# A change to a kernel

A Trainium2 kernel in raw Bass. Each change is traced through the code before it is run; then its result is given, and at the end why.

## The inputs

From the reference program:

~~~python
D_MODEL = 1024
BATCH = 1
SEQ = 512
DEPTH = 1
DEC_BATCH = 1
DEC_SEQ = 64
PAST_LEN = 128
CHUNK = 64
D_MIX = D_MODEL
D_A = D_MIX // 2
DK_A = 128
DV_A = 128
H_A = D_A // DV_A
A_CONV = 4
D_B = D_MIX // 4
B_BLOCKS = 4
B_BW = D_B // B_BLOCKS
B_CONV = 4
RG_C = 8.0
D_C = D_MIX - D_A - D_B
H_C = 4
DK_C = D_C // H_C
DV_C = D_C // H_C
N_MEM = 256
MEM_HEADS = 4
MEM_HEAD_DIM = D_MODEL // MEM_HEADS
D_FF = 2816
FFN_CONV = 3
RMS_EPS = 1e-6
IN_SIZES = (3 * D_A, D_A, H_A, H_A, D_B, D_B, H_C * DK_C, H_C * DK_C, D_C, D_C)
N_IN = sum(IN_SIZES)
kernel_name = "hybrid_gdn_rglru_hgrn2_stream_step"
~~~

The reference program's inputs, by name, type and shape:

~~~text
x_prompt: float32 [1, 512, 1024]
x_sample: float32 [1, 64, 1024]
cache_mem_k: float32 [1, 1, 256, 4, 256]
cache_mem_v: float32 [1, 1, 256, 4, 256]
state_a_conv: float32 [1, 1, 3, 1536]
state_a_S: float32 [1, 1, 4, 128, 128]
state_b_conv: float32 [1, 1, 3, 256]
state_b_h: float32 [1, 1, 256]
state_c_S: float32 [1, 1, 4, 64, 64]
state_ffn_conv: float32 [1, 1, 2, 5632]
mem_prompt: float32 [1, 256, 1024]
norm_mix: float32 [1, 1024]
w_in: float32 [1, 1024, 3592]
a_conv_w: float32 [1, 4, 1536]
a_A_log: float32 [1, 4]
a_dt_bias: float32 [1, 4]
a_norm: float32 [1, 128]
b_conv_w: float32 [1, 4, 256]
b_conv_b: float32 [1, 256]
b_w_r: float32 [1, 4, 64, 64]
b_b_r: float32 [1, 256]
b_w_i: float32 [1, 4, 64, 64]
b_b_i: float32 [1, 256]
b_lambda: float32 [1, 256]
c_lb_logits: float32 [1, 256]
c_norm: float32 [1, 64]
w_out: float32 [1, 1024, 1024]
norm_attn: float32 [1, 1024]
norm_mem: float32 [1, 1024]
w_q: float32 [1, 1024, 1024]
w_k: float32 [1, 1024, 1024]
w_v: float32 [1, 1024, 1024]
w_o: float32 [1, 1024, 1024]
norm_ffn: float32 [1, 1024]
w_up: float32 [1, 1024, 5632]
ffn_conv_w: float32 [1, 3, 5632]
ffn_conv_b: float32 [1, 5632]
w_down: float32 [1, 2816, 1024]
norm_final: float32 [1024]
~~~

## The kernel

This version passes the check below. Parts that the changes do not touch are left out, as marked.

~~~python
from contextlib import ExitStack
import concourse.bass as bass
from concourse import mybir
F32 = mybir.dt.float32
F32R = mybir.dt.float32r
U32 = mybir.dt.uint32
ALU = mybir.AluOpType
ACT = mybir.ActivationFunctionType
AX_X = mybir.AxisListType.X
P = 128
D = 1024
KC = D // P
# ... lines 13 to 25 left out
TILES = 5
LEVELS = 7
class Steps:
    def __init__(self, sem, rounds):
        self.sem, self.value, self.made = sem, {}, 0
        for r, names in rounds:
            for name in names:
                assert (r, name) not in self.value
                self.value[(r, name)] = len(self.value) + 1
    def at(self, r, name):
        return self.sem, self.value[(r, name)]
    def did(self, r, name):
        self.made += 1
        assert self.value[(r, name)] == self.made, (r, name)
        return self.sem, 1
# ... lines 41 to 53 left out
    for kind in ("b_x", "b_gate", "c_q", "c_f", "c_i"):
# ... lines 55 to 63 left out
OUTS = outputs_of_products()
G_OF = {o: g for g, o in enumerate(OUTS)}
# ... lines 66 to 77 left out
PAIR = {}
for _g, (_kind, _i) in enumerate(OUTS):
    PAIR[_g] = 0 if _kind in ("z", "c_g") else _g % 2 if _g < G_OF[("w_out", 0)] else (_g - G_OF[("w_out", 0)]) % 2
PREV = {g: max([x for x in range(g) if PAIR[x] == PAIR[g]], default=None) for g in PAIR}
# ... lines 82 to 86 left out
def hg_phases(c):
# ... lines 88 to 90 left out
    return out + ["kd", "kdt", "o", "ss", "on"]
def schedule():
# ... lines 93 to 97 left out
    def upto(kind, i):
        n = G_OF[(kind, i)] + 1
        part = [x for x in prod if x < n]
        del prod[:len(part)]
        return [y for g in part for y in parts(g) + [("post", g)]]
    def with_norm(s, kind):
        got = upto(kind, 0)
# ... lines 105 to 123 stand in the diff
    seq = [(c, ph) for c in range(TILES) for ph in gdn_phases(c)]
    hg = [(c, ph) for c in range(TILES) for ph in hg_phases(c)]
    lag = 1
    total, h, f = len(seq) + lag, 0, 0
    for i in range(total):
        for p, at in ((0, i), (2, 0), (1, i - lag)):
# ... lines 130 to 137 left out
            if 0 <= at < len(seq):
                c, ph = seq[at]
                if ph == "o" and c:
                    out.append(("gdn", c - 1, p, "oz"))
                out.append(("gdn", c, p, ph))
                if ph == f"T{levels_of(c) - 1}" and c < TILES - 1:
                    out.append(("gdn", c + 1, p, "diag"))
                if at == len(seq) - 1:
                    out += [("gdn", c, p, "oz")] + ([("mo", 0), ("mo", 1)] + wo[2:4] if p == 0 else [])
            if f < len(fill) and f * FILL_STEPS < (2 * i + p + 1) * len(fill):
                out.append(fill[f])
                f += 1
    out += [("hg", TILES - 1, "oz"), ("mo", 6), ("mo", 7)] + wo[4:6] + [("mo", 2), ("mo", 3)] + wo[6:8] + [("mix_out",)]
# ... lines 151 to 160 stand in the diff
            out += [("kt", i - 4)]
    out += [("norm", 1)]
    for i in range(8):
        got, h = upto("w_q", i), (i - 2) // 2
        if i == 1:
            got = [("kt", j) for j in range(4, 8)] + got
        if i >= 2:
            a, b = [[("s", "exp"), ("norm",)], [("pt",), ("pv",)]][i % 2]
            got = got[:2] + [("att", h, x) for x in a] + got[2:6] + [("att", h, x) for x in b] + got[6:]
# ... lines 170 to 176 stand in the diff
    out += [("split", 2, i) for i in range(8)] + with_norm(2, "up_gate")
    out += upto("up_val", NF - 1)
    for i in range(8):
        out += upto("down", i) + [("y", i - 1)] * (i > 0) + [("square", 3, i), ("y_weights", i)] + [("ends",)] * (i == 1)
# ... lines 181 to 186 left out
def build(nc, x_prompt, x_sample, cache_mem_k, cache_mem_v, state_a_conv, state_a_S, state_b_conv, state_b_h, state_c_S,
# ... lines 188 to 193 left out
    with ctx:
        def sb(name, shape, dt=F32, into=ctx):
            return into.enter_context(nc.sbuf_tensor("t_" + name, shape, dt))
        def sem(name):
            return ctx.enter_context(nc.semaphore(name))
# ... lines 199 to 240 left out
        hK = sb("hK", [P, 2, P], into=mix_ctx)
# ... lines 242 to 246 left out
        hQ, att = (xbT[:].rearrange("p a b -> p (a b)")[:, i * 512:(i + 1) * 512].rearrange("p (a b i) -> p a b i", a=2, b=2)
# ... lines 248 to 273 left out
        tail_f = sb("tail_f", [P, 2, 2, 44], into=ffn_ctx)
        ffn_ctx.close()
        pg = [ctx.enter_context(nc.psum_tensor(f"pg{i}", [P, 2, 512], F32)) for i in range(2)]
        pm = ctx.enter_context(nc.psum_tensor("pm", [P, 4, 512], F32))
        A, B, C, DD = (pm[:, i, :] for i in range(4))
# ... lines 279 to 284 stand in the diff
        def Tp(i, p):
            return heads(tmp[:, i, :])[:, 2 * p:2 * p + 2, :]
        def heads(ap):
            return ap.rearrange("p (h i) -> p h i", h=HEADS)
        def cols(v, n):
# ... lines 290 to 304 left out
        w_high = sem("w_high")
        w_low = sem("w_low")
        slot_done = sem("slot_done")
        SCHED = schedule()
        names = {
# ... lines 310 to 318 stand in the diff
        }
        order = {}
        for key, rounds in names.items():
            order[key] = Steps(sem(key), rounds)
        start_pe, start_dve, start_act, feed_act, feed_dve, norm_pe, norm_act = (order[k] for k in (
            "start_pe", "start_dve", "start_act", "feed_act", "feed_dve", "norm_pe", "norm_act"))
        def post_dve_names(kind, i):
            taps = [f"tap{j}" for j in range(CONV.get(kind, 0))]
            return ((["zero"] if (kind, i) == ("up_gate", 0) else []) + ["evac"] + (["state", "tail"] if kind in CONV else []) + taps + (["prod"] if kind == "up_val" else []))
        post_dve = Steps(sem("post_dve"), [(g, post_dve_names(*OUTS[g])) for g in range(len(OUTS))])
        post_act = Steps(sem("post_act"), [(g, {"qkv": ["silu"], "c_q": ["silu"], "b_gate": ["gelu"], "up_gate": ["silu"],
                                                "up_val": ["hi"], "z": ["silu"], "c_g": ["silu"], "c_f": ["sig"]}.get(OUTS[g][0], [])) for g in range(len(OUTS))])
        post_pool = Steps(sem("post_pool"), [(G_OF[("up_val", f)], ["lo"]) for f in range(NF)])
        gate_pe = Steps(sem("gate_pe"), [(0, ["turn", "gl"])])
        gate_dve = Steps(sem("gate_dve"), [(0, ["clear", "rows", "rows4", "arg", "pos", "neg", "g0", "g", "gc", "gl", "kd", "be"])])
        gate_act = Steps(sem("gate_act"), [(0, ["beta", "eA", "exp", "ln", "egc", "ekd"])])
# ... lines 335 to 337 left out
        rg_act = Steps(sem("rg_act"), [(0, ["exp", "ln"])] + [(1 + i, ["r", "i"]) for i in range(2)] + [
            (4 + i, ["a", "th"]) for i in range(2)] + [(6, ["mult"])])
        l2_pe = Steps(sem("l2_pe"), [(i, ["ss"]) for i in range(8)])
        l2_act = Steps(sem("l2_act"), [x for i in range(1, 12) for x in [(i - 3, ["ln"])] * (0 <= i - 3 < 8) + [(i - 1, ["sq"])] * (i - 1 < 8)] + [
# ... lines 342 to 351 left out
        gdn_act = [Steps(sem(f"gdn_act{p}"), [(c, ["gbe", "PT", "egb", "X0"] + per_level(c, "T", "T") + [
            "vn", "o", "osq", "ln", "exp"]) for c in range(TILES)]) for p in range(2)]
# ... lines 354 to 359 left out
        hg_dve = Steps(sem("hg_dve"), [(c, ["q0", "dk1", "dq1"] + [
            x for l in range(1, levels_of(c) + 1) for x in [f"qa{l}", f"qb{l}", f"att{l - 1}"] + (
                [f"dk{l + 1}", f"dq{l + 1}"] if l < levels_of(c) else [f"att{l}"])] + [
            "S00", "S10", "S01", "S11", "on"]) for c in range(TILES)])
        hg_act = Steps(sem("hg_act"), [(c, ["v0", "v1"] + [f"E{l}" for l in range(1, levels_of(c) + 1)] + [
            "ek0", "ek1", "eq", "eb", "kdt", "o", "osq", "ln", "exp"]) for c in range(TILES)])
        hg_pool = Steps(sem("hg_pool"), [(c, ["k0"] + [f"k{l}" for l in range(1, levels_of(c) + 1)] + ["kd", "qe"]) for c in range(TILES)])
        mo_pe = Steps(sem("mo_pe"), [(0, ["st"])])
# ... lines 368 to 374 stand in the diff
        at_pe = Steps(sem("at_pe"), [(h, ["s", "t", "pv"]) for h in range(HEADS)])
        at_dve = Steps(sem("at_dve"), [(0, ["clear"])] + [(h, ["max", "max4", "nmax", "rec", "norm", "norm4", "o0", "o1", "os"])
                                                         for h in range(HEADS)])
        at_act = Steps(sem("at_act"), [(h, [f"exp{c}" for c in range(TILES)] + ["pt0", "pt1", "pts"]) for h in range(HEADS)])
        ho_act = Steps(sem("ho_act"), [(j, ["hi"]) for j in range(8)])
        ho_dve = Steps(sem("ho_dve"), [(j, ["lo"]) for j in range(8)])
        y_dve = Steps(sem("y_dve"), [(k, ["w"]) for k in range(KC)] + [(KC, [f"y{c}" for c in (0, 2, 4)])])
        y_pe = Steps(sem("y_pe"), [(k, ["t"]) for k in range(KC)])
        y_act = Steps(sem("y_act"), [(k, ["y", "y4"]) for k in range(KC)] + [(KC, ["ln", "exp", "y1", "y3"])])
# ... lines 384 to 387 left out
        G_WOUT, G_WK, G_WQ, G_WO, G_UP, G_DOWN = (G_OF[(k, 0)] for k in ("w_out", "w_k", "w_q", "w_o", "up_gate", "down"))
        G_LAST_IN = G_WOUT - 1
# ... lines 390 to 408 left out
        def _(sp):
# ... lines 410 to 431 left out
            for n in range(len(SLOTS)):
# ... lines 433 to 445 left out
                if OUTS[g] == ("w_q", 0):
                    sp.wait_ge(*mem_pe.at(KC - 1, "t"))
                    sp.wait_ge(*mem_act.at(0, "sq1"))
# ... lines 449 to 456 left out
        def _(pe):
            def mm(out, lhsT, rhs, start=True, stop=True):
                return pe.matmul(out, lhsT, rhs, start=start, stop=stop)
            def part(g, n, k):
                kind, i = OUTS[g]
                ps = pg[PAIR[g]]
# ... lines 463 to 465 left out
                if begins:
                    if PREV[g] is None:
                        pe.wait_ge(*start_dve.at(0, "mix"))
                    else:
                        pe.wait_ge(*post_dve.at(PREV[g], "evac"))
                    if g == G_WK:
                        pe.wait_ge(*mem_dve.at(KC - 1, "lo"))
# ... lines 473 to 478 stand in the diff
                    pe.wait_ge(w_low, n + 1)
                if kind in ("w_k", "w_v"):
                    wh, wl = (w[:, n % HL, :].rearrange("p (k n) -> p k n", k=4) for w in (WH, WL))
                    for t in range(2):
                        o = ps[:, t, 0:N_MEM]
                        mh, ml = (m[:, 4 * j + k, t * P:(t + 1) * P] for m in (memH, memL))
                        mm(o, mh, wh[:, k, :], begins, False)
                        mm(o, mh, wl[:, k, :], False, False)
                        q = mm(o, ml, wh[:, k, :], False, ends)
                else:
                    wh, wl = (w[:, n % HL, :].rearrange("p (k n) -> p k n", k=KC) for w in (WH, WL))
                    xh, xl = (FH, FL) if kind == "down" else (XH, XL)
                    kk = OUT_ORDER[k] if g == G_WOUT else 8 * j + k
                    if g in (0, G_UP):
                        pe.wait_ge(*feed_dve.at(0 if g == 0 else 2, f"lo{k}"))
                    if g == G_WOUT:
                        pe.wait_ge(*mo_dve.at(kk, "lo"))
                    if g in (G_WO, G_WO + 1):
                        pe.wait_ge(*ho_dve.at(k, "lo"))
                    if g == G_DOWN:
                        pe.wait_ge(*post_pool.at(G_OF[("up_val", kk)], "lo"))
# ... lines 500 to 504 left out
            def norm(s):
                pe.wait_ge(*feed_dve.at(s, f"ns{KC - 1}"))
# ... lines 507 to 518 left out
            def start():
                pe.wait_ge(const_ready, EARLY_CONSTS)
                pe.wait_ge(mix_loaded, 16)
                pe.transpose(pg[1][:, 0, 0:KC], par_nat[0:KC, 0, :], ident[0:KC, 0:KC]).then_inc(*start_pe.did(0, "mix"))
# ... lines 523 to 533 left out
            def params():
# ... lines 535 to 541 left out
                mm(A[:, 0:8], ones[0:1, :], row8[0:1, :]).then_inc(*start_pe.did(0, "row8"))
            def gate_rows(part):
                if part == 0:
                    pe.wait_ge(*post_dve.at(0, "evac"))
# ... lines 546 to 550 left out
                if part == 2:
                    pe.wait_ge(*gate_dve.at(0, "g"))
                    mm(DD[:, 0:TILES * 4], upto_m[:], gv[:, 1, 0:TILES * 4])
                    mm(DD[:, 32:48], ones[:], gv[:, 1, 0:16])
                    mm(DD[:, 48:52], ones[0:SAMPLE, :], gv[0:SAMPLE, 1, 16:20]).then_inc(*gate_pe.did(0, "gl"))
            def l2(i):
# ... lines 557 to 563 stand in the diff
                q.then_inc(*l2_pe.did(i, "ss"))
            def rg(i):
                if i > 1:
                    return
                pe.wait_ge(*post_dve.at(G_OF[("b_x", i)], "tap3"))
# ... lines 569 to 571 left out
                else:
                    pe.wait_ge(*l2_act.at(7, "ln"))
                for gate in range(2):
                    for h in range(2):
                        q = mm(pm[:, 2 * gate + h, 0:HALF], wr_bd[:, gate, i, :], xbT[:, i, h * HALF:(h + 1) * HALF])
                q.then_inc(*rg_pe.did(i, "gates"))
            def gdn(c, p, ph):
# ... lines 579 to 583 left out
                def each(out, lhs, rhs):
                    for h in range(2):
                        q = mm(out(h), lhs(h), rhs(h))
                    return q
                S = heads(Sa[:, 1 if c == TILES - 1 else 0, :])[:, 2 * p:2 * p + 2, :]
                qT_, kT_ = (qkvT[:, 4 * x + 2 * p:4 * x + 2 * p + 2, t0:t0 + n] for x in range(2))
                Pb, Qb = PAIR_BANKS[p]
                if ph == "rows":
                    if c == 0:
                        pe.wait_ge(*l2_dve.at(7, "n"))
# ... lines 594 to 600 stand in the diff
                    for x in range(2):
                        for h in range(2):
                            q = pe.transpose(half_of(Pb, x)[0:n, h, :], qkvT[:, 4 * (1 + x) + 2 * p + h, t0:t0 + n], ident[:])
                    q.then_inc(*did(c, "rows"))
                    pe.wait_ge(*pool_.at(c, "db"))
                    for x in range(2):
                        for h in range(2):
                            q = mm(half_of(Qb, x)[:, h, 0:n], ones[0:n, :], half_of(SQ[:, p, :], x)[0:n, h, 0:n])
# ... lines 609 to 653 left out
                elif ph == "ss":
                    pe.wait_ge(*act_.at(c, "osq"))
                    mm(half_of(level_banks(p, last)[0], 1)[:, :, 0:n], ones[:], T(0)[:, :, 0:n]).then_inc(*did(c, "ss"))
            def hg(c, ph):
                n, t0 = tile_len(c), tile_at(c)
                d4 = DD.rearrange("p (a b i) -> p a b i", a=2, b=2)
                d2 = DD[:, 0:256].rearrange("p (a i) -> p a i", a=2)
                if ph == "v":
                    pe.wait_ge(*post_dve.at(G_OF[("c_i", 1)], "evac"))
                    if c == 0:
                        pe.wait_ge(*rg_act.at(2, "i"))
                    else:
                        pe.wait_ge(*hg_act.at(c - 1, "ln"))
                    for i in range(2):
                        q = pe.transpose(d2[0:n, i, :], cvT[:, i, t0:t0 + n], ident[:])
                    q.then_inc(*hg_pe.did(c, "v"))
                elif ph[0] == "a":
# ... lines 671 to 682 stand in the diff
                    pe.wait_ge(*hg_dve.at(c, f"att{levels_of(c)}"))
                    for i in range(2):
                        q = pe.transpose(d2[0:n, i, :], hK[:, i, 0:n], ident[:])
                    q.then_inc(*hg_pe.did(c, "kd"))
                elif ph == "o":
# ... lines 688 to 692 left out
                    for i in range(2):
                        mm(d4[:, 0, i, 0:n], Sx[:, i, :], hE[:, i, 0:n], True, False)
                        mm(d4[:, 0, i, 0:n], vpad[0:n, i, 0, :], att[0:n, i, 0, 0:n], False, False)
                        q = mm(d4[:, 0, i, 0:n], vpad[0:n, i, 1, :], att[0:n, i, 1, 0:n], False, True)
# ... lines 697 to 701 left out
                elif ph == "ss":
                    pe.wait_ge(*hg_dve.at(c, "S11"))
                    pe.wait_ge(*hg_act.at(c, "osq"))
                    mm(d4[:, 0, :, 0:n], half_ones[:], hE[:, :, 0:n]).then_inc(*hg_pe.did(c, "ss"))
            def mix_out():
                pe.wait_ge(*gdn_dve[0].at(TILES - 1, "S"))
                pe.wait_ge(*gdn_act[0].at(TILES - 1, "ln"))
# ... lines 709 to 711 left out
            def mem(k):
                pe.wait_ge(mem_loaded, 16)
                if k >= 2:
                    pe.wait_ge(*mem_dve.at(k - 2, "lo"))
                else:
                    pe.wait_ge(*gdn_act[1].at(TILES - 1, "ln"))
                    pe.wait_ge(*gdn_dve[1].at(TILES - 1, "S"))
                    pe.wait_ge(*hg_act.at(TILES - 1, "ln"))
# ... lines 720 to 722 left out
            def kt(j):
                src = Kn if j < 4 else nat
                if j == 0:
                    pe.wait_ge(*post_dve.at(G_OF[("w_k", 3)], "evac"))
                    pe.wait_ge(*mem_dve.at(KC - 1, "lo"))
                    pe.wait_ge(*mo_act.at(8, "st"))
                if j == 4:
                    pe.wait_ge(cache_loaded, 16)
                    pe.wait_ge(*norm_act.at(1, "ln"))
# ... lines 732 to 738 left out
            def attention(h, ph):
                if ph == "s":
                    pe.wait_ge(*post_dve.at(G_OF[("w_q", 2 * h + 1)], "evac"))
# ... lines 742 to 780 left out
            def ends():
                pe.wait_ge(*norm_act.at(2, "ln"))
# ... lines 783 to 785 left out
            def finish():
                pe.wait_ge(*feed_dve.at(3, f"ns{KC - 1}"))
# ... lines 788 to 798 left out
        def _(v):
# ... lines 800 to 806 left out
            def start():
                v.wait_ge(*start_pe.at(0, "mix"))
                v.tensor_copy(par[:, 0:KC], pg[1][:, 0, 0:KC]).then_inc(*start_dve.did(0, "mix"))
# ... lines 810 to 812 left out
            def params():
# ... lines 814 to 821 left out
            def square(s, k):
                if k:
                    v.wait_ge(*feed_act.at(s, f"sq{k}"))
                    settle(feed_dve)
                    v.tensor_tensor(NS[:], NS[:], SQ[:, k % 2, :], ALU.add).then_inc(*feed_dve.did(s, f"ns{k}"))
            def split(s, k):
                name = ("mix", "attn", "ffn")[s]
                v.wait_ge(*feed_act.at(s, f"hi{k}"))
                v.scalar_tensor_tensor(XL[:, k, :], xT[:, k, :], col(name, k), XH[:, k, :].bitcast(F32), ALU.mult,
                                       ALU.subtract).then_inc(*feed_dve.did(s, f"lo{k}"))
# ... lines 832 to 839 left out
            def post(g):
# ... lines 841 to 843 left out
            def evacuate(g):
                kind, i = OUTS[g]
                ps = pg[PAIR[g]]
                if (kind, i) == ("up_gate", 0):
                    v.wait_ge(*at_pe.at(3, "pv"))
                    v.memset(pre_f[:, 0, 0:PRE], 0.0).then_inc(*post_dve.did(g, "zero"))
                v.wait_ge(slot_done, LAST_SLOT[g] + 1)
                if kind in ("w_out", "w_o", "down"):
                    if kind == "down":
                        pass
                    v.tensor_tensor(halves(xT[:, i, :]), ps[:, :, 0:HALF], halves(xT[:, i, :]), ALU.add)\
                        .then_inc(*post_dve.did(g, "evac"))
                    return
                if kind in ("w_k", "w_v"):
                    v.wait_ge(*mem_act.at(0, "exp"))
# ... lines 859 to 861 left out
                    q.then_inc(*post_dve.did(g, "evac"))
                    return
                v.wait_ge(*norm_act.at(0 if g < G_WOUT else 1 if kind == "w_q" else 2, "exp"))
                if kind == "gates":
                    v.tensor_tensor(halves(gT[:]), ps[0:8, :, 0:HALF], Rh[0:8], ALU.mult).then_inc(*post_dve.did(g, "evac"))
                    return
                if kind not in CONV:
                    to = {"z": zT, "b_gate": gateT, "c_q": cqT, "c_f": ckT, "c_i": cvT, "c_g": cgT, "w_q": qT}[kind]
                    v.tensor_tensor(halves(to[:, i, :]), ps[:, :, 0:HALF], Rh, ALU.mult).then_inc(*post_dve.did(g, "evac"))
# ... lines 871 to 875 left out
                v.tensor_tensor(halves(pre[:, PRE:PRE + TOK]), ps[:, :, 0:HALF], Rh, ALU.mult).then_inc(*post_dve.did(g, "evac"))
# ... lines 877 to 880 left out
                v.tensor_copy(pre[:, PRE + S0 - taps + 1:PRE + S0], past).then_inc(*post_dve.did(g, "state"))
# ... lines 882 to 889 left out
                q.then_inc(*post_dve.did(g, "tail"))
# ... lines 891 to 894 left out
                if kind == "up_val" and i:
                    v.wait_ge(*post_pool.at(g - 2, "lo"))
# ... lines 897 to 899 left out
                if bias is None:
                    v.tensor_scalar(acc, pre[:, off:off + TOK], w0, None, ALU.mult).then_inc(*post_dve.did(g, "tap0"))
                else:
                    v.tensor_scalar(acc, pre[:, off:off + TOK], w0, bias, ALU.mult, ALU.add).then_inc(*post_dve.did(g, "tap0"))
                for j in range(1, taps):
                    settle(post_dve)
                    v.scalar_tensor_tensor(acc, pre[:, off + j:off + j + TOK], par[:, wcol[j]:wcol[j] + 1], acc, ALU.mult,
                                           ALU.add).then_inc(*post_dve.did(g, f"tap{j}"))
                if kind == "up_val":
                    v.wait_ge(*post_act.at(g - 1, "silu"))
                    settle(post_dve)
                    v.tensor_tensor(fv[:], fg[:], fv[:], ALU.mult).then_inc(*post_dve.did(g, "prod"))
            def gv_(r):
                return gv[:, r, 0:TILES * HEADS]
            def gate_rows(part):
# ... lines 915 to 927 left out
                if part == 1:
                    v.wait_ge(*gate_act.at(0, "ln"))
# ... lines 930 to 934 left out
                if part == 2:
                    v.wait_ge(*gate_pe.at(0, "gl"))
                    v.tensor_copy(gv_(2), DD[:, 0:TILES * HEADS]).then_inc(*gate_dve.did(0, "gc"))
                    v.tensor_copy(gv_(5), DD[:, 32:32 + TILES * HEADS]).then_inc(*gate_dve.did(0, "gl"))
# ... lines 939 to 949 left out
            def rg(part):
                if part == 0:
# ... lines 952 to 954 left out
                    v.wait_ge(*rg_act.at(0, "ln"))
# ... lines 956 to 987 left out
            def hg_prep():
# ... lines 989 to 999 left out
                v.memset(hQ, 0.0).then_inc(*hgp_dve.did(0, "q"))
# ... lines 1001 to 1013 left out
            def gdn(c, p, ph):
# ... lines 1015 to 1066 left out
                elif ph == "o":
                    S = heads(Sa[:, 1 if c == TILES - 1 else 0, :])[:, 2 * p:2 * p + 2, :]
# ... lines 1069 to 1073 left out
                elif ph == "on":
                    o = qkvT[:, 2 * p:2 * p + 2, t0:t0 + n]
                    v.wait_ge(*act_.at(c, "exp"))
                    v.scalar_tensor_tensor(o, o, col("a_norm"), T(6)[:, :, 0:n], ALU.mult, ALU.mult).then_inc(*did("on"))
                elif ph == "oz":
                    o = qkvT[:, 2 * p:2 * p + 2, t0:t0 + n]
                    v.wait_ge(*gdn_dve[p].at(c, "on"))
                    v.wait_ge(*post_act.at(G_OF[("z", 2 * p + 1)], "silu"))
                    v.tensor_tensor(o, o, zT[:, 2 * p:2 * p + 2, t0:t0 + n], ALU.mult).then_inc(*gdn_oz[p].did(c, "oz"))
            def hg(c, ph):
# ... lines 1084 to 1090 stand in the diff
                def exponents(l):
                    s = 1 << (l - 1)
                    bb, E = parts(cbT[:, :, t0:t0 + n], s), parts(hE[:, :, 0:n], s)
                    ref = bb[:, :, :, 0, s - 1:s].to_broadcast([P, 2, n // (2 * s), s])
                    if l > 1:
                        v.wait_ge(*hg_pool.at(c, f"k{l - 1}"))
                    settle(hg_dve)
                    v.tensor_tensor(E[:, :, :, 0, :], ref, bb[:, :, :, 0, :], ALU.subtract).then_inc(*D_(f"dk{l}"))
                    v.tensor_tensor(E[:, :, :, 1, :], bb[:, :, :, 1, :], ref, ALU.subtract).then_inc(*D_(f"dq{l}"))
# ... lines 1100 to 1105 stand in the diff
                        v.tensor_tensor(aq, dq, over(ident[0:n, 0:n], HEADS), ALU.mult).then_inc(*D_("att0"))
                if ph == "v":
                    if c:
                        v.wait_ge(*hg_pe.at(c - 1, "S"))
# ... lines 1110 to 1113 left out
                    for par_ in range(2):
                        r = slice(64 * par_, 64 * par_ + 64)
                        q = v.tensor_copy(hQ[r, :, par_, 0:n], cqT[r, :, t0:t0 + n])
# ... lines 1117 to 1141 left out
                elif ph == "on":
                    o = cqT[:, :, t0:t0 + n]
                    v.wait_ge(*hg_act.at(c, "exp"))
                    v.scalar_tensor_tensor(o, o, col("c_norm"), hE[:, :, 0:n], ALU.mult, ALU.mult).then_inc(*D_("on"))
                elif ph == "oz":
                    o = cqT[:, :, t0:t0 + n]
                    v.wait_ge(*hg_dve.at(c, "on"))
# ... lines 1149 to 1152 left out
            def mo(j):
                v.wait_ge(*mo_act.at(j, "hi"))
                v.tensor_tensor(XL[:, j, :], mixed(j), XH[:, j, :].bitcast(F32), ALU.subtract).then_inc(*mo_dve.did(j, "lo"))
            def mem(k):
                v.wait_ge(*mem_act.at(1 + k, "hi"))
                v.scalar_tensor_tensor(memL[:, k, :], pm[:, 2 + k % 2, 0:N_MEM], col("mem", k), memH[:, k, :].bitcast(F32),
                                       ALU.mult, ALU.subtract).then_inc(*mem_dve.did(k, "lo"))
            def attention(h, ph):
# ... lines 1161 to 1170 left out
                elif ph == "norm":
                    v.wait_ge(*at_act.at(h, f"exp{TILES - 1}"))
                    v.reciprocal(rec, total).then_inc(*at_dve.did(h, "rec"))
                    settle(at_dve)
                    v.tensor_tensor(prob[:, 0:4, :], prob[:, 0:4, :], cols(rec[:, 0:4], N_MEM), ALU.mult).then_inc(*at_dve.did(h, "norm"))
                    v.tensor_scalar(prob[0:SAMPLE, 4, :], prob[0:SAMPLE, 4, :], rec[0:SAMPLE, 4:5], None, ALU.mult)\
                        .then_inc(*at_dve.did(h, "norm4"))
                elif ph == "pv":
                    v.wait_ge(*at_pe.at(h, "pv"))
                    for d in range(2):
                        v.tensor_copy(qT[:, 2 * h + d, 0:PROMPT], (B, DD)[d]).then_inc(*at_dve.did(h, f"o{d}"))
                    v.tensor_copy(qT[:, 2 * h:2 * h + 2, S0:TOK], C[:, 256:256 + 2 * SAMPLE].rearrange("p (d t) -> p d t", d=2))\
                        .then_inc(*at_dve.did(h, "os"))
            def heads_out(j):
                v.wait_ge(*ho_act.at(j, "hi"))
                v.tensor_tensor(XL[:, j, :], qT[:, j, :], XH[:, j, :].bitcast(F32), ALU.subtract).then_inc(*ho_dve.did(j, "lo"))
            def y_weights(k):
                v.wait_ge(*feed_act.at(3, f"sq{k}"))
# ... lines 1189 to 1193 left out
            def finish():
                v.wait_ge(*y_act.at(KC, "exp"))
# ... lines 1196 to 1205 left out
        def _(act):
# ... lines 1207 to 1228 left out
            def square(s, k):
                if s:
                    act.wait_ge(*post_dve.at((G_WOUT, G_WO, G_DOWN)[s - 1] + k, "evac"))
                if k == 0:
                    if s:
                        act.wait_ge(*norm_pe.at(s - 1, "ss"))
                    f(NS[:], xT[:, k, :], ACT.Square).then_inc(*feed_act.did(s, f"sq{k}"))
                else:
                    if k >= 2:
                        act.wait_ge(*feed_dve.at(s, f"ns{k - 1}" if k == 2 else f"ns{k - 2}"))
                    f(SQ[:, k % 2, :], xT[:, k, :], ACT.Square).then_inc(*feed_act.did(s, f"sq{k}"))
            def split(s, k):
# ... lines 1241 to 1250 left out
                f(XH[:, k, :], xT[:, k, :], ACT.Identity, scale=col(("mix", "attn", "ffn")[s], k)).then_inc(*feed_act.did(s, f"hi{k}"))
            def norm(s):
# ... lines 1253 to 1255 left out
                if s:
                    act.wait_ge(*post_dve.at((0, G_WOUT, G_WO)[s] - 1, "evac"))
                f(R[:].rearrange("p (h t) -> p h t", h=2), pm[:, 0:2, 0:HALF], ACT.Ln, bias=EPS, scale=1.0 / D).then_inc(*norm_act.did(s, "ln"))
                act.wait_ge(*norm_act.at(s, "ln"))
                f(R[:], R[:], ACT.Exp, scale=-0.5).then_inc(*norm_act.did(s, "exp"))
            def post(g):
                kind, i = OUTS[g]
                split_weights(LAST_SLOT[g] + HL)
                if kind == "qkv":
                    act.wait_ge(*post_dve.at(g, "tap3"))
                    f(qkvT[:, i, :], qkvT[:, i, :], ACT.Silu).then_inc(*post_act.did(g, "silu"))
                if kind == "c_q":
                    act.wait_ge(*post_dve.at(g, "evac"))
                    f(cqT[:, i, :], cqT[:, i, :], ACT.Silu).then_inc(*post_act.did(g, "silu"))
                if kind == "c_f":
                    act.wait_ge(*post_dve.at(g, "evac"))
                    f(ckT[:, i, :], ckT[:, i, :], ACT.Sigmoid).then_inc(*post_act.did(g, "sig"))
                if kind in ("z", "c_g"):
                    act.wait_ge(*post_dve.at(g, "evac"))
                    to = {"z": zT, "c_g": cgT}[kind][:, i, :]
                    f(to, to, ACT.Silu).then_inc(*post_act.did(g, "silu"))
                if kind == "b_gate":
                    act.wait_ge(*post_dve.at(g, "evac"))
                    f(gateT[:, i, :], gateT[:, i, :], ACT.Gelu_apprx_tanh).then_inc(*post_act.did(g, "gelu"))
                if kind == "up_gate":
                    act.wait_ge(*post_dve.at(g, "tap2"))
                    f(fg[:], fg[:], ACT.Silu).then_inc(*post_act.did(g, "silu"))
                if kind == "up_val":
                    act.wait_ge(*post_dve.at(g, "prod"))
                    f(FH[:, i, :], fv[:], ACT.Copy).then_inc(*post_act.did(g, "hi"))
            def gv_(r):
                return gv[:, r, 0:TILES * HEADS]
            def gate_rows(part):
                if part == 0:
# ... lines 1290 to 1295 left out
                    f(gv_(4), gv_(4), ACT.Exp, scale=-1.0).then_inc(*gate_act.did(0, "exp"))
                    act.wait_ge(*gate_act.at(0, "exp"))
                    f(gv_(4), gv_(4), ACT.Ln, bias=1.0).then_inc(*gate_act.did(0, "ln"))
# ... lines 1299 to 1305 left out
            def l2sq(i):
                if i >= 2:
                    act.wait_ge(*l2_pe.at(i - 2, "ss"))
                else:
                    act.wait_ge(*feed_dve.at(0, f"ns{KC - 1}"))
                act.wait_ge(*post_act.at(G_OF[("qkv", i)], "silu"))
                f(SQ[:, i % 2, :], qkvT[:, i, :], ACT.Square).then_inc(*l2_act.did(i, "sq"))
            def l2(i):
                act.wait_ge(*l2_pe.at(i, "ss"))
                f(rg_tmp(i).rearrange("p (h t) -> p h t", h=2), pm[:, 2 * (i % 2):2 * (i % 2) + 2, 0:HALF], ACT.Ln, bias=EPS)\
                    .then_inc(*l2_act.did(i, "ln"))
            def l2exp():
                act.wait_ge(*l2_act.at(7, "ln"))
                f(rg_tmp(0, 4), rg_tmp(0, 4), ACT.Exp, scale=-0.5, bias=LN_SCALE).then_inc(*l2_act.did(8, "exp0"))
                f(rg_tmp(4, 4), rg_tmp(4, 4), ACT.Exp, scale=-0.5).then_inc(*l2_act.did(8, "exp1"))
            def rg(part):
                if part == 0:
                    act.wait_ge(*rg_dve.at(0, "abs"))
                    f(small[:, 50:52], small[:, 50:52], ACT.Exp, scale=-1.0).then_inc(*rg_act.did(0, "exp"))
                    act.wait_ge(*rg_act.at(0, "exp"))
                    f(small[:, 50:52], small[:, 50:52], ACT.Ln, bias=1.0).then_inc(*rg_act.did(0, "ln"))
# ... lines 1327 to 1341 left out
            def hg_prep():
# ... lines 1343 to 1346 left out
            def gdn(c, p, ph):
# ... lines 1348 to 1352 left out
                if ph == "rows":
                    act.wait_ge(*pe_.at(c, "gb"))
                    if c:
                        act.wait_ge(*dve.at(c - 1, "on"))
# ... lines 1357 to 1397 left out
                elif ph == "ss":
                    act.wait_ge(*pe_.at(c, "ss"))
                    f(T(6)[:, :, 0:n], half_of(level_banks(p, last)[0], 1)[:, :, 0:n], ACT.Ln, bias=EPS, scale=1.0 / P).then_inc(*own.did(c, "ln"))
                    act.wait_ge(*own.at(c, "ln"))
                    f(T(6)[:, :, 0:n], T(6)[:, :, 0:n], ACT.Exp, scale=-0.5).then_inc(*own.did(c, "exp"))
            def hg(c, ph):
                n, t0 = tile_len(c), tile_at(c)
                D_ = lambda name: hg_act.did(c, name)
                d4 = DD.rearrange("p (a b i) -> p a b i", a=2, b=2)
                d2 = DD[:, 0:256].rearrange("p (a i) -> p a i", a=2)
                def E(l):
                    act.wait_ge(*hg_dve.at(c, f"dq{l}"))
# ... lines 1410 to 1418 left out
                elif ph == f"a{levels_of(c)}":
                    act.wait_ge(*hg_pool.at(c, f"k{levels_of(c)}"))
                    act.wait_ge(*hg_dve.at(c, f"qb{levels_of(c)}"))
# ... lines 1422 to 1429 left out
                elif ph == "o":
                    act.wait_ge(*hg_pe.at(c, "o"))
                    act.wait_ge(*hg_pe.at(c, "S"))
                    f(cqT[:, :, t0:t0 + n], d4[:, 0, :, 0:n], ACT.Copy).then_inc(*D_("o"))
                    f(hE[:, :, 0:n], d4[:, 0, :, 0:n], ACT.Square).then_inc(*D_("osq"))
                    if c >= TILES - 2:
                        r, to = (0, pc_S) if c == TILES - 2 else (1, sc_S)
                        act.wait_ge(*hg_dve.at(c, "S11"))
# ... lines 1438 to 1440 left out
                elif ph == "ss":
                    act.wait_ge(*hg_pe.at(c, "ss"))
                    f(hE[:, :, 0:n], d4[:, 0, :, 0:n], ACT.Ln, bias=EPS, scale=1.0 / 64).then_inc(*D_("ln"))
                    act.wait_ge(*hg_act.at(c, "ln"))
                    f(hE[:, :, 0:n], hE[:, :, 0:n], ACT.Exp, scale=-0.5).then_inc(*D_("exp"))
            def mixed(j):
                return qkvT[:, j, :] if j < 4 else gateT[:, j - 4, :] if j < 6 else cqT[:, j - 6, :]
            def mo(j):
# ... lines 1449 to 1455 left out
                f(XH[:, j, :], mixed(j), ACT.Copy).then_inc(*mo_act.did(j, "hi"))
# ... lines 1457 to 1465 left out
            def memsq():
                act.wait_ge(mem_loaded, 16)
                act.wait_ge(stored, 16 * MIX_STORES)
                for t in range(2):
                    f(Kn[:, t, :], nat[:, t, :], ACT.Square, accum_out=mstat[:, t:t + 1]).then_inc(*mem_act.did(0, f"sq{t}"))
                act.wait_ge(*mem_act.at(0, "sq1"))
                f(mstat[:, 2:4], mstat[:, 0:2], ACT.Ln, bias=EPS, scale=1.0 / D).then_inc(*mem_act.did(0, "ln"))
                act.wait_ge(*mem_act.at(0, "ln"))
                f(mstat[:, 4:6], mstat[:, 2:4], ACT.Exp, scale=-0.5).then_inc(*mem_act.did(0, "exp"))
            def mem(k):
                act.wait_ge(*mem_pe.at(k, "t"))
                f(memH[:, k, :], pm[:, 2 + k % 2, 0:N_MEM], ACT.Identity, scale=col("mem", k)).then_inc(*mem_act.did(1 + k, "hi"))
            def kt(j):
                if j == 0:
                    act.wait_ge(*post_dve.at(G_OF[("w_k", 3)], "evac"))
                    act.dma_start(mem_k_out[0, 0].rearrange("(c p) h d -> p c (h d)", p=P), Kn[:]).then_inc(stored, 16)
                if j == 4:
                    act.wait_ge(*post_dve.at(G_OF[("w_v", 3)], "evac"))
# ... lines 1484 to 1487 left out
            def attention(h, ph):
                if ph == "exp":
                    act.wait_ge(*at_dve.at(h, "nmax"))
                    for c in range(TILES):
                        n = tile_len(c)
                        f(prob[0:n, c, :], pm[0:n, c // 2, (c % 2) * 256:(c % 2 + 1) * 256], ACT.Exp, scale=1.0 / 16,
                          bias=astat[0:n, 1, c:c + 1], accum_out=astat[0:n, 2, c:c + 1]).then_inc(*at_act.did(h, f"exp{c}"))
                elif ph == "pt":
                    act.wait_ge(*at_pe.at(h, "t"))
                    for t in range(2):
                        f(PT[:, t, 0:PROMPT], (DD, A)[t], ACT.Copy).then_inc(*at_act.did(h, f"pt{t}"))
# ... lines 1499 to 1539 left out
        def _(pool):
# ... lines 1541 to 1598 left out
            def post(g):
# ... lines 1600 to 1605 left out
                    pool.tensor_tensor(FL[:, i, :], fv[:], FH[:, i, :].bitcast(F32), ALU.subtract).then_inc(*post_pool.did(g, "lo"))
            def gdn(c, p, ph):
# ... lines 1608 to 1639 left out
            def hg(c, ph):
# ... lines 1641 to 1648 left out
                elif ph[0] == "b":
                    l = int(ph[1:])
                    s = 1 << (l - 1)
                    def first(ap):
# ... lines 1653 to 1697 left out
~~~

## The check

Each version is built for the chip and then run in the instruction-level simulator with its race detector on. The run must end, and the outputs must be finite and agree with the reference within bounds. A version can fail by a data race, a semaphore race, a deadlock, NaN or inf, wrong values, a read of memory that it has not written, or a refusal by the build. The simulator fills memory that was never written with NaN and refuses most reads of bytes that still belong to an earlier tile. The race detector takes semaphore waits and drains, with what follows from them, as order. Queue order serves between TensorE's matmuls and transposes, except in the row-tile case below; on another engine it does not order a compute instruction's write after an earlier compute instruction's read, whatever the distance. It also counts as data races, when nothing orders them, two engines on one PSUM bank and 32-partition quadrant, reads included; two matmuls from different row tiles of one tiling mode into one bank and quadrant; and two Pool instructions in which different Q7 cores both read or both write the same 16 partitions, the cores being counted from each operand's start partition. A wait on an engine's compute instruction covers its earlier compute instructions. Most reads of SBUF or PSUM bytes last written under another tensor's name are refused, padding included.

## Change 1, to the kernel above

~~~diff
--- before.py
+++ after.py
@@ -105,19 +105,19 @@
         return got[:-1] + [("norm", s), got[-1]]
     first = upto("gates", 0)
     for k in range(KC):
-        out += [("x", k), ("split", 0, k)]
+        out += [("x", k), ("split", 0, k), ("square", 0, k)]
         if k >= 3:
             out += first[k - 3:k - 2]
-    out += first[KC - 3:-1] + [("params",)] + [("square", 0, k) for k in range(KC)] + upto("qkv", 0)[:-1]
-    out += [("norm", 0), first[-1], ("post", 1), ("gate_rows", 0)]
+    out += first[KC - 3:-1] + [("params",)] + upto("qkv", 0)[:-1]
+    out += [("norm", 0), first[-1], ("post", 1)]
     for i in range(1, 12):
         got = upto("qkv", i)
         out += got[:-1] + [("l2", i - 3)] * (0 <= i - 3 < 8) + got[-1:] + [("l2sq", i - 1)] * (i - 1 < 8)
-        out += [("gate_rows", i)] * (i < 4)
+        out += [("gate_rows", i - 1)] * (i < 5)
     out += upto("b_x", 0) + [("l2exp",)] + upto("b_x", 1) + upto("b_gate", 1)
     for i, (kind, j) in enumerate([("c_q", 0), ("c_q", 1), ("c_f", 0), ("c_f", 1), ("c_i", 0)]):
-        out += [("rg", i)] + upto(kind, j)
-    out += [("hg_prep",)] + [("gdn", 0, p, "diag") for p in range(2)] + upto("c_i", 1)
+        out += [("rg", i)] + [("gdn", 0, p, "diag") for p in range(2) if p == i] + upto(kind, j)
+    out += [("hg_prep",)] + upto("c_i", 1)
     fill = upto("c_g", 1)
     wo = upto("w_out", 0)
     fill += [("mo", 4), ("mo", 5)] + wo[:2]
@@ -151,10 +151,10 @@
     out += wo[8:] + [("square", 1, 0)]
     for i in range(1, 8):
         out += upto("w_out", i) + [("square", 1, i)]
-        if i == 4:
+        if i >= 4:
+            out += [("mem", k) for k in range(3 * (i - 4), min(KC, 3 * (i - 3)))]
+        if i == 6:
             out += [("memsq",)]
-        if i >= 4:
-            out += [("mem", 2 * (i - 4)), ("mem", 2 * (i - 4) + 1)]
     for i in range(8):
         out += upto(("w_k", "w_v")[i // 4], i % 4) + [("split", 1, i)]
         if i >= 4:
@@ -170,7 +170,7 @@
         out += got
     p0, p1 = upto("w_o", 0), upto("w_o", 1)
     ho = [("heads_out", j) for j in range(8)]
-    out += ho[:3] + p0[:1] + [("att", 3, "s"), ("att", 3, "exp")] + ho[3:6] + p0[1:5] + [("att", 3, "norm")] + p0[5:6] + p1[:1]
+    out += ho[:3] + [("att", 3, "s"), ("att", 3, "exp")] + p0[:1] + ho[3:6] + p0[1:5] + [("att", 3, "norm")] + p0[5:6] + p1[:1]
     out += [("att", 3, "pt")] + p1[1:4] + [("att", 3, "pv")] + ho[6:] + p1[4:6] + p0[6:] + [("square", 2, 0)] + p1[6:] + [("square", 2, 1)]
     for i in range(2, 8):
         out += upto("w_o", i) + [("square", 2, i)]
@@ -279,6 +279,8 @@
         PAIR_BANKS = ((pm[:, 0, :], pm[:, 1, :]), (pm[:, 2, :], pg[1][:, 1, :]))
         def half_of(bank, i):
             return bank[:, 256 * i:256 * i + 256].rearrange("p (h i) -> p h i", h=2)
+        def hg_bank(l):
+            return pg[1][:, 0, :] if l % 2 else DD
         def level_banks(p, l):
             b = PAIR_BANKS[p]
             return (b[1], b[0]) if l % 2 else (b[0], b[1])
@@ -310,9 +312,9 @@
             "start_pe": [(0, ["mix"] + [f"x{k}" for k in range(KC)] + ["par", "row8"])],
             "start_dve": [(0, ["mix"] + [f"x{k}" for k in range(KC)] + ["par", "pad"])],
             "start_act": [(0, [f"x{k}" for k in range(KC)])],
-            "feed_act": [(0, [f"hi{k}" for k in range(KC)] + [f"sq{k}" for k in range(KC)])] + [
+            "feed_act": [(0, [x + str(k) for k in range(KC) for x in ("hi", "sq")])] + [
                 (s, [f"sq{k}" for k in range(KC)] + [f"hi{k}" for k in range(KC) if s < 3]) for s in range(1, 4)],
-            "feed_dve": [(0, [f"lo{k}" for k in range(KC)] + [f"ns{k}" for k in range(1, KC)])] + [
+            "feed_dve": [(0, ["lo0"] + [x + str(k) for k in range(1, KC) for x in ("lo", "ns")])] + [
                 (s, [f"ns{k}" for k in range(1, KC)] + [f"lo{k}" for k in range(KC) if s < 3]) for s in range(1, 4)],
             "norm_pe": [(s, ["ss"]) for s in range(4)],
             "norm_act": [(s, ["ln", "exp"]) for s in range(3)],
@@ -368,7 +370,7 @@
         mo_act = Steps(sem("mo_act"), [(j, ["hi"]) for j in OUT_ORDER] + [(8, ["st"])])
         mo_dve = Steps(sem("mo_dve"), [(j, ["lo"]) for j in OUT_ORDER])
         mem_pe = Steps(sem("mem_pe"), [(k, ["t"]) for k in range(KC)])
-        mem_act = Steps(sem("mem_act"), [(0, ["sq0", "sq1", "ln", "exp"])] + [(1 + k, ["hi"]) for k in range(KC)])
+        mem_act = Steps(sem("mem_act"), [(1 + k, ["hi"]) for k in range(KC)] + [(0, ["sq0", "sq1", "ln", "exp"])])
         mem_dve = Steps(sem("mem_dve"), [(k, ["lo"]) for k in range(KC)])
         kt_pe = Steps(sem("kt_pe"), [(j, ["t"]) for j in range(8)])
         kt_act = Steps(sem("kt_act"), [(j, ["t"]) for j in range(8)])
@@ -473,6 +475,7 @@
                     if g == G_WQ:
                         pe.wait_ge(*feed_dve.at(1, f"lo{KC - 1}"))
                     if g == G_WOUT + 1:
+                        pe.wait_ge(*hg_dve.at(TILES - 1, "on"))
                         pe.wait_ge(*gdn_act[1].at(TILES - 1, "ln"))
                         pe.wait_ge(*gdn_dve[1].at(TILES - 1, "S"))
                 if k == 0:
@@ -557,7 +560,7 @@
                 pe.wait_ge(*l2_act.at(i, "sq"))
                 if i >= 2:
                     pe.wait_ge(*l2_act.at(i - 2, "ln"))
-                else:
+                elif i:
                     pe.wait_ge(*gate_dve.at(0, "gl"))
                 for h in range(2):
                     q = mm(pm[:, 2 * (i % 2) + h, 0:HALF], ones[:], SQ[:, i % 2, h * HALF:(h + 1) * HALF])
@@ -594,7 +597,7 @@
                         pe.wait_ge(*post_act.at(G_OF[("qkv", 11)], "silu"))
                         pe.wait_ge(*rg_act.at(2, "i"))
                         if p:
-                            pe.wait_ge(*post_dve.at(PREV[G_WOUT + 1] if PAIR[G_WOUT + 1] else PREV[G_WOUT], "evac"))
+                            pe.wait_ge(*post_dve.at(PREV[G_WOUT + 1], "evac"))
                     else:
                         pe.wait_ge(*dve.at(c - 1, "S"))
                         pe.wait_ge(*act_.at(c - 1, "ln"))
@@ -671,12 +674,14 @@
                     l = int(ph[1:])
                     pe.wait_ge(*hg_pool.at(c, f"k{l}"))
                     pe.wait_ge(*hg_dve.at(c, f"qb{l}" if l else "q0"))
-                    if l:
-                        pe.wait_ge(*hg_dve.at(c, f"att{l - 1}"))
-                    else:
+                    if l > 1:
+                        pe.wait_ge(*hg_dve.at(c, f"att{l - 2}"))
+                    elif l and c == 0:
+                        pe.wait_ge(*post_dve.at(PREV[G_WOUT + 1], "evac"))
+                    elif l == 0:
                         pe.wait_ge(*hg_act.at(c, "v1"))
                     for i in range(2):
-                        q = mm(d4[0:n, i, :, 0:n], hK[:, i, 0:n], hQ[:, i, :, 0:n])
+                        q = mm(hg_bank(l).rearrange("p (a b i) -> p a b i", a=2, b=2)[0:n, i, :, 0:n], hK[:, i, 0:n], hQ[:, i, :, 0:n])
                     q.then_inc(*hg_pe.did(c, f"A{l}"))
                 elif ph == "kdt":
                     pe.wait_ge(*hg_pool.at(c, "kd"))
@@ -1084,7 +1089,6 @@
                 n, t0 = tile_len(c), tile_at(c)
                 d4 = DD.rearrange("p (a b i) -> p a b i", a=2, b=2)
                 aq = att.rearrange("p a b i -> p (a b) i")[0:n, :, 0:n]
-                dq = heads(DD)[0:n, :, 0:n]
                 D_ = lambda name: hg_dve.did(c, name)
                 def parts(ap, s):
                     return ap.rearrange("p i (b h r) -> p i b h r", h=2, r=s)
@@ -1100,6 +1104,7 @@
                 def keep(l):
                     v.wait_ge(*hg_pe.at(c, f"A{l}"))
                     settle(hg_dve)
+                    dq = heads(hg_bank(l))[0:n, :, 0:n]
                     if l:
                         v.copy_predicated(aq, over(lev[0:n, l - 1, 0:n].bitcast(U32), HEADS), dq).then_inc(*D_(f"att{l}"))
                     else:
~~~

### Trace

**Step 1, the hunks.**
- Schedule head: `("square", 0, k)` goes beside `("split", 0, k)`. `gate_rows` parts 0 to 3 move from i=0..3 to i=1..4. `("gdn", 0, p, "diag")` moves beside `rg(0)` and `rg(1)`. Touches NS, SQ, gv, pm.
- w_out block: `mem` goes up to three per trip at i=4,5,6, and `memsq` moves behind it. Touches memH, memL, Kn, nat, mstat.
- w_o block: `("att", 3, "s")` and `"exp"` come before `p0[:1]`.
- New `hg_bank(l)`: pg[1] bank 0 for odd levels, DD for even.
- `feed_act`, `feed_dve` and `mem_act` are renumbered.
- `G_WOUT + 1` gains a wait on `hg_dve.at(TILES - 1, "on")`.
- `l2`: the `gl` wait applies to i=1 only.
- gdn rows: the PREV expression is shortened.
- hg A{l}: waits `att{l-2}`, or an evacuation for c=0, l=1; the output bank varies.
- DVE `dq` moves into `keep`.

**Step 2, numbering of the feed semaphores.** Does each `did` arrive in the listed order? ACT issues hi0, sq0, hi1, sq1, and so on to hi7, sq7, as the comprehension gives. DVE issues lo0, nothing for square 0 (`if k:`), then lo1, ns1, through lo7, ns7. The list is `["lo0"]` followed by lo/ns pairs, so values 1 to 15 match. `norm(0)` waits for ns7, still the last value. The assertions in `did` hold.

**Step 3, SQ and NS in the early squares.** Sq0 writes NS and sq1 writes SQ[1]; ns1 waits for sq1, which covers sq0. Sq2 writes SQ[0] after ns1. Sq3 rewrites SQ[1] with `ns{k-2}` = ns1, its reader. Sq7 waits for ns5, the reader of SQ[1]. DVE's `settle(feed_dve)` precedes each NS update. Split k on ACT reads the same xT[:, k], so the square behind it sees written data. Whether SQ or NS shares bytes with start-up staging is in left-out lines.

**Step 4, does interleaving close a wait cycle?** Part k-3 of g=0 waits for `lo{k-3}`, of a chunk already issued. ACT sq4 waits for ns2, issued two chunks before. Every target precedes its waiter in the common schedule, so no cycle forms.

**Step 5, gate_rows and l2.** PE at i=3 issues l2(0), then gate_rows(2); at i=4 it issues l2(1). An i=0 wait on `gl` would now name a later PE product, hence a deadlock, and `elif i:` removes it. L2(1) waits for `gl`, made by DVE in gate_rows(2) at i=3, which is earlier. Is l2(0) safe without it? It writes pm banks 0 and 1. Their last printed reader is the norm `Ln` on `pm[:, 0:2]`; l2(0) waits for `l2_act.at(0, "sq")`, later on ACT, which covers it. The `gl` products lie in DD. The bank of `turn` is left out. L2(1) uses banks 2 and 3, and DVE's `gl` copy is the last printed gate reader of DD, so it closes.

**Step 6, early diag.** Pool's `db` fills SQ[:, p]; PE reads it under `pool_.at(c, "db")`. The last l2 use of SQ is l2(7) at i=10, issued before either diag. The Pool lines that order the write after it are left out and unchanged. The gate values come from i≤4. Nothing printed makes diag wait for rg(2) or hg_prep, and gdn semaphores are separate from theirs, so the numbering is not disturbed.

**Step 7, the new bank, first tile.** Who else uses pg[1] bank 0? PAIR is 0 for z and c_g. The w_out 0 product has PAIR 0, so its fill parts write pg[0]. Gdn p=1 holds `pg[1][:, 1, :]`, a different 2 KiB bank. The Trainium skill's PSUM page makes collisions a matter of bank and quadrant, so these do not meet. For c=0, l=1 PE waits for `post_dve.at(PREV[G_WOUT + 1], "evac")`, the last PAIR 1 product before w_out 1. That ends DVE's read.

**Step 8, levels run by hand.** A full tile has 7 levels.
- A0 writes DD after v1, ACT's read of the transposed values.
- A1 writes pg[1][0]; for c>0 it needs att7 of c-1 finished. A0 waited for `q0` of c, later on DVE than all of c-1's levels, and A1 follows on PE.
- A2 writes DD after att0; A3 writes pg[1][0] after att1; A7 after att5, its bank's previous reader.
- `kd` writes DD after att7, and so after att6.
- The sample tile has 4 levels; A4 waits for att2 and `kd` for att4.

`keep(l)` takes `hg_bank(l)` with the same parity, and its `A{l}` wait orders the read.

**Step 9, did dropping the att{l-1} wait expose hK or hQ?** DVE issues qa1, qb1 before att0. So qa1's safety against A0 could never come from keep(0). Likewise Pool k1 runs off dq1, also before att0. Those waits on A{l-1} have to be separate ones, in left-out lines, and none is removed here. The att mask is written only on DVE with `settle(hg_dve)` in `keep`. A partial sum is not involved: each A matmul has start and stop true, and its two `i` column ranges are disjoint.

**Step 10, handing the bank back.** W_out 1 writes pg[1]. Its old PREV wait covers only the product before the mixing. The added `hg_dve.at(TILES - 1, "on")` is later than att3 of the last tile, so bank 0 is free; the gdn waits cover bank 1. DVE's `on` is in the schedule before `mix_out`, so no cycle.

**Step 11, gdn rows wait.** G_WOUT+1 has PAIR (1)%2 = 1, so the old conditional picked the same value.

**Step 12, mem order.** i=4 gives k=0,1,2; i=5 gives 3,4,5; i=6 gives 6,7 then memsq; i=7 gives range(9,8), empty. ACT makes hi0..hi7, then sq0, sq1, ln, exp, as renumbered. PE for k≥2 waits for `mem_dve.at(k - 2, "lo")`, freeing pm[2 + k%2]. SP's wait on sq1 still covers the nat reads, and w_k's evacuation waits for `exp`. The memH values do not use mstat.

**Step 13, a wait that moved with memsq.** `act.wait_ge(stored, 16 * MIX_STORES)` stood before every memH write on ACT, and through `hi` before memL. Now Kn's write still follows it, but those of memH and memL do not. Do memH or memL lie on bytes an outgoing store still reads, such as pc_S or sc_S? The allocations are left out, as are the Pool lines before the nat load. A DMA's source is released by its completion semaphore, and no printed wait for it now stands before these writes, so an overlap would be a data race. Kn alone would justify the printed wait; the point stays open.

**Step 14, attention and w_o.** Head 3's `s` writes pm after the w_q evacuations; `p0[:1]` writes pg[0]. The banks are disjoint and both consumers keep their order, and `at_*` and `ho_*` count separately. It closes.

**Step 15, weighing.** No printed line shows a certain fault. The riskiest new access is the odd-level matmul into pg[1] bank 0, closed at entry by the PREV evacuation wait and at exit by `hg_dve.at(TILES - 1, "on")`. The moved `stored` wait is the main remaining doubt, a possible data race through storage that is not printed; the early diag is second. The forecast is a pass.

Verdict before the run: it passes the check (chance of passing: 66 in 100).

### Result

The version passed the check.

## Why change 1 passed

A near version deadlocked:

~~~text
DeadlockException: Deadlock detected!
simulate(): machine quiescent with 30 timeline(s) still parked — deadlock:
  Core 0: PE waits for DVE, DVE waits for PE.
  Core 0: PE is stuck at I-708 (Matmult, kernel.py:461): gate_dve (Sem128) is 8 and must be >= 10. DVE I-8490 (TensorCopy, 
~~~

From that version to this one:

~~~diff
--- before.py
+++ after.py
@@ -561,5 +561,5 @@
                 if i >= 2:
                     pe.wait_ge(*l2_act.at(i - 2, "ln"))
-                else:
+                elif i:
                     pe.wait_ge(*gate_dve.at(0, "gl"))
                 for h in range(2):
~~~

The easiest place to break is the first `l2` product on TensorE. Change 1 turns `[("gate_rows", i)] * (i < 4)` into `[("gate_rows", i - 1)] * (i < 5)`, so part 2 runs at i=3. In that trip `[("l2", i - 3)]` puts `l2(0)` ahead of it. TensorE issues the `gl` products in part 2, and DVE's `gc` and `gl` copies wait for them with `v.wait_ge(*gate_pe.at(0, "gl"))`.

The near version kept `else:`, so `l2(0)` also waited for `gate_dve.at(0, "gl")`. Counting the names in `gate_dve`, `g` is 8 and `gl` is 10. The message says "gate_dve (Sem128) is 8 and must be >= 10", with PE stuck at a Matmult and DVE at a TensorCopy, likely the `gc` copy. The product that would release DVE stands behind the waiting matmul on the same queue.

`elif i:` takes the wait from `l2(0)` alone. `l2(0)` writes pm banks 0 and 1, and its `sq` wait covers the earlier norm `Ln` that reads them. `l2(1)` comes at i=4, after part 2, and keeps the wait; it writes banks 2 and 3. The rule comes from the code's queue order and from the message: a wait must not need a later instruction of its own queue. In the old schedule part 2 ran at i=2, before `l2(0)`, which made the same wait harmless.

The trace in hindsight. Step 5 decided it: it found that an i=0 wait on `gl` "would now name a later PE product, hence a deadlock", and the near run shows exactly that. One detail, in step 8, does not fit the printed inputs. Step 15 ranked the matmul into pg[1] bank 0 as the riskiest access; the passing run found no race there, but no run shown removes one of that bank's waits.

Step 8's "The sample tile has 4 levels" is false by the inputs: `DEC_BATCH = 1` and `DEC_SEQ = 64` give 64 sample tokens, and with blocks that double per level this makes 6 levels, so `kd` waits for att6 and the last odd level in step 10 is att5, not att3. `levels_of` itself is not printed. Both conclusions stand, since the waits follow `levels_of(c)` and `on` comes after every att. Step 9's account of Pool `k1`, step 6's order for `db` and step 3's staging doubt rest on left-out lines. The pass settles step 13's `stored` doubt and step 6's early diag for the simulator only; a chip run is not run.

To carry over. When a schedule change moves one block past another on an in-order queue, check each wait in the block now earlier for a value whose producer chain needs an instruction of the block now later. If such a wait is dropped, name what still frees the banks written there.
